# A change to a kernel

A Trainium2 kernel in raw Bass. Each change is traced through the code before it is run; then its result is given, and at the end why.

## The inputs

From the reference program:

~~~python
D_MODEL = 1024
BATCH = 1
SEQ = 512
DEPTH = 2
DEC_BATCH = 8
DEC_SEQ = 4
PAST_LEN = 256
PAGE_SIZE = 128
HEAD_DIM = 64
N_HEADS_A = 6
N_KV_A = 2
N_HEADS_B = 6
N_IDX_HEADS = 4
IDX_DIM = 64
TOPK_MAX = 256
POOL_WINDOWS = (2, 4, 8, 16)
N_POOL_GROUPS = 4
POOL_GROUP_DIM = 64
POOL_STATE = 15
WIDTH_A = N_HEADS_A * HEAD_DIM
WIDTH_KV_A = N_KV_A * HEAD_DIM
WIDTH_B = N_HEADS_B * HEAD_DIM
WIDTH_C = N_POOL_GROUPS * POOL_GROUP_DIM
MIX_WIDTH = WIDTH_A + WIDTH_B + WIDTH_C
IN_SPLITS = (WIDTH_A, WIDTH_KV_A, WIDTH_KV_A, N_IDX_HEADS * IDX_DIM, IDX_DIM, N_IDX_HEADS, WIDTH_B, WIDTH_B, WIDTH_B, WIDTH_C)
IN_WIDTH = sum(IN_SPLITS)
D_FF = 2816
CONV_WIDTH = 3
PLE_DIM = 256
ROPE_THETA = 10000.0
Q_BLOCK = 128
EPS = 1e-6
kernel_name = 'hybrid_dsa_stickbreak_pool_decoder_step'
~~~

The reference program's inputs, by name, type and shape:

~~~text
x_prompt: float32 [1, 512, 1024]
x_sample: float32 [8, 4, 1024]
cache_a_k: float32 [2, 20, 128, 2, 64]
cache_a_v: float32 [2, 20, 128, 2, 64]
cache_idx_k: float32 [2, 20, 128, 64]
cache_b_k: float32 [2, 20, 128, 6, 64]
cache_b_v: float32 [2, 20, 128, 6, 64]
state_pool: float32 [2, 8, 15, 256]
state_conv: float32 [2, 8, 2, 2816]
page_table: int32 [8, 2]
p_prompt: float32 [2, 1, 512, 256]
p_sample: float32 [2, 8, 4, 256]
g_attn: float32 [2, 1024]
w_in: float32 [2, 1024, 2372]
g_q_a: float32 [2, 64]
g_k_a: float32 [2, 64]
w_pool: float32 [2, 4, 64, 64]
pool_scale: float32 [2, 256]
w_out: float32 [2, 1024, 1024]
g_ffn: float32 [2, 1024]
w_up: float32 [2, 1024, 5632]
conv_w: float32 [2, 3, 2816]
conv_b: float32 [2, 2816]
w_down: float32 [2, 2816, 1024]
g_ple: float32 [2, 1024]
w_ple_gate: float32 [2, 1024, 1024]
w_ple_proj: float32 [2, 256, 1024]
~~~

## The kernel

This version passes the check below. Parts that the changes do not touch are left out, as marked.

~~~python
from contextlib import ExitStack
import concourse.bass as bass
import numpy as np
from concourse import mybir
F32 = mybir.dt.float32
F32R = mybir.dt.float32r
BF16 = mybir.dt.bfloat16
I32 = mybir.dt.int32
ALU = mybir.AluOpType
ACT = mybir.ActivationFunctionType
AX = mybir.AxisListType
P = 128
D = 1024
KD = D // P
LAYERS = 2
TP = 512
NB = 8
NS = 4
TS = NB * NS
T = TP + TS
HALF = T // 2
PAST = 256
PAGE = 128
NPAGES = NB * PAST // PAGE
NPOOL = NPAGES * 5 // 4
HD = 64
DFF = 2816
KF = DFF // P
PLE = 256
EPS = 1e-6
TOKW = [P, P, P, P, TS]
TILES = len(TOKW)
# ... lines 33 to 35 left out
U_IN, U_F, U_OUT, U_UP, U_DOWN, U_PROJ, U_GATE = 0, 12, 20, 28, 72, 96, 98
UNITS = 106
RAW, SPLIT = 4, 2
# ... lines 39 to 52 left out
ND = 960
V_ATTN, V_FFN, V_PLE, V_CW, V_CB, V_PS = 0, 8, 16, 24, 90, 112
NV = 114
# ... lines 56 to 98 left out
def build(nc, t_in, t_out):
    ctx = ExitStack()
    with ctx:
        def sb(name, shape, dt=F32, where=None):
            return (where or ctx).enter_context(nc.sbuf_tensor(name, shape, dt))
# ... lines 104 to 108 left out
        con_bf = sb("con_bf", [P, 4, P], BF16)
# ... lines 110 to 121 left out
        V = sb("V", [P, TILES, 512], F32, att)
        dcon = sb("dcon", [P, ND], F32, att)
# ... lines 124 to 182 left out
        IK = sb("IK", [P, NPAGES, HD], F32, dec)
# ... lines 184 to 186 left out
        st_d = sb("st_d", [96, 2, 4], F32, dec)
        bb_n = sb("bb_n", [TS, TS], BF16, dec)
        wic = sb("wic", [P, 1], F32, dec)
# ... lines 190 to 198 stand in the diff
        acc = sb("acc", [P, T], F32, ple)
        ple.close()
        edge = ExitStack()
        xy = sb("xy", [P, 5, D], F32, edge)
        mask = sb("mask", [P, 2 * P], F32, edge)
        edge.close()
        whole.close()
# ... lines 206 to 217 stand in the diff
        Cr = sb("Cr", [P, 2, T], F32, ffn)
        bH = sb("bH", [P, KD, T], F32R, ffn)
        bL = sb("bL", [P, KD, T], F32R, ffn)
        ffn.close()
        ps = ctx.enter_context(nc.psum_tensor("ps", [P, 8, 512], F32))
        per_layer = {}
        def sg(name, per=1):
# ... lines 225 to 231 stand in the diff
        w_ld = [sg(f"w_ld{s}", 0) for s in range(RAW)]
        w_hi, w_lo, w_used = sg("w_hi", UNITS), sg("w_lo", UNITS), sg("w_used", UNITS)
        vec_ld, vec_tr, vec_ev = sg("vec_ld", 6 * 16), sg("vec_tr"), sg("vec_ev")
        lay_ld = sg("lay_ld", 6 * 16)
        h_new = sg("h_new", 24)
        n_zero, n_sq, n_add, n_ss, n_rec = sg("n_zero", 3), sg("n_sq", 24), sg("n_add", 21), sg("n_ss", 3), sg("n_rec", 3)
        a_hi, a_lo = sg("a_hi", 24), sg("a_lo", 24)
# ... lines 239 to 259 left out
        ik_mm, ik_ev, ik_sc = sg("ik_mm", 2), sg("ik_ev", 2), sg("ik_sc", 1)
        kt_mm, kt_ev, kq_mm = sg("kt_mm", NPAGES), sg("kt_ev", NPAGES), sg("kq_mm", NPAGES)
# ... lines 262 to 264 left out
        vp_use, d_hi, d_lo = sg("vp_use", NPAGES), sg("d_hi", 2), sg("d_lo", 2)
        st_ld, st_tr, st_ev, g_zero = sg("st_ld", 16), sg("st_tr", 1), sg("st_ev", 1), sg("g_zero", 1)
        g_ev, g_pre, c_1, c_2, c_3 = sg("g_ev", KF), sg("g_pre", KF), sg("c_1", KF), sg("c_2", KF), sg("c_3", KF)
        s_g, s_r, s_mul = sg("s_g", KF), sg("s_r", KF), sg("s_mul", KF)
        v_mul, f_hi, f_lo, g_keep = sg("v_mul", KF), sg("f_hi", KF), sg("f_lo", KF), sg("g_keep", KF)
        p_ld, pp_tr, pp_hi, pp_lo = sg("p_ld", 32), sg("pp_tr", 1), sg("pp_hi", 3), sg("pp_lo", 3)
# ... lines 271 to 274 left out
        ident = con[:, C_ID:C_ID + P]
        ntri, nones, mean = con[:, C_NTRI:C_NTRI + P], con[:, C_NONE:C_NONE + P], con[:, C_ONE:C_ONE + P]
        eps, one = con[:, C_EPS:C_EPS + 1], con[:, C_1:C_1 + 1]
        id_bf, bb_bf, ba_bf = con_bf[:, 0, :], con_bf[:, 1, :], con_bf[:, 2, :]
        def hold(eng):
# ... lines 280 to 286 stand in the diff
        F_BANK = [1, 3, 5, 6, 6, 6, 6, 6]
        def act_at(of, f):
            return of[:, bass.ds(f, 1), :].rearrange("p o n -> p (o n)")
        def halves(ap2):
            return ap2.rearrange("p (h n) -> p h n", h=2)
        def psh(b):
            return ps[:, b:b + 2, 0:HALF]
# ... lines 294 to 297 left out
        def normed(i):
            return (aH, aL) if i % 3 == 0 else (bH, bL)
# ... lines 300 to 330 left out
        qim = a_tmp[:, :, :].rearrange("p a n -> p (a n)")[:, 0:NB * P].rearrange("p (b n) -> p b n", n=P)
        def k_page(pg):
            if pg == 0:
                return dcon[:, 0:512]
# ... lines 335 to 341 left out
                return VP[:, pg, :]
            return V[:, pg - 4, :] if pg < 8 else k_page(pg - 8)
        block = ctx.enter_context(nc.Block())
# ... lines 345 to 354 stand in the diff
                for name, row, n in (("g_attn", V_ATTN, KD), ("g_ffn", V_FFN, KD), ("g_ple", V_PLE, KD),
                                     ("conv_b", V_CB, KF), ("pool_scale", V_PS, 2)):
                    sp.dma_start(raw[row:row + n, :], t_in[name][L, :].rearrange("o (k p) -> (o k) p", p=P)).then_inc(vec_ld, 16)
                sp.dma_start(raw[V_CW:V_CW + 3 * KF, :], t_in["conv_w"][L, :, :].rearrange("o j (k p) -> (o j k) p", p=P)).then_inc(vec_ld, 16)
            for l in range(LAYERS):
                L = bass.ds(l, 1)
                def at(s, n):
                    return l * per_layer[s.name] + n
                def load_unit(u, i=0, per_turn=0):
                    sp.wait_ge(w_lo, at(w_lo, u + i * per_turn + 1))
                    hold(sp)
                    L = bass.ds(l + u // UNITS, 1)
                    slot = raw_slot(l, u)
                    raw = w_raw[slot]
                    u = u % UNITS
                    k8 = raw[:, :].rearrange("p (k n) -> p k n", k=8)
                    if u < U_F:
                        a, b = CHUNK[u // 4]
                        src = [(raw[:, :].rearrange("p (k n) -> p k n", k=2)[:, :, 0:b - a],
                                t_in["w_in"][L, 2 * P * (u % 4):2 * P * (u % 4 + 1), a:b].rearrange("o (k p) n -> p (o k) n", p=P))]
                    elif u < U_OUT:
                        c = F_COL[u - U_F]
                        src = [(k8, t_in["w_in"][L, :, c:c + P].rearrange("o (k p) n -> p (o k) n", p=P))]
                    elif u < U_UP:
                        m = u - U_OUT
                        w = t_in["w_out"][L, :, m * P:m * P + P]
                        src = [(k8[HD * n:HD * n + HD, 0:3, :],
                                w[:, 3 * HD * n:3 * HD * (n + 1), :].rearrange("o (j p) n -> p (o j) n", p=HD)) for n in range(2)]
                        src.append((k8[:, 3:8, :], w[:, 3 * P:, :].rearrange("o (k p) n -> p (o k) n", p=P)))
                    elif u < U_DOWN:
                        f2, val = (u - U_UP) // 2, (u - U_UP) % 2
                        cols = bass.ds(i * (P * per_turn // 2) + (f2 * P + val * DFF), P)
                        src = [(k8, t_in["w_up"][L, :, cols].rearrange("o (k p) n -> p (o k) n", p=P))]
                    elif u < U_PROJ:
# ... lines 389 to 391 left out
                        src = [(k8[:, 0:nk, :], t_in["w_down"][L, D * part_:D * part_ + nk * P, cols].rearrange("o (k p) n -> p (o k) n", p=P))]
                    elif u < U_GATE:
                        q = u - U_PROJ
                        src = [(raw[:, :].rearrange("p (k n) -> p k n", k=2),
                                t_in["w_ple_proj"][L, :, 512 * q:512 * q + 512].rearrange("o (k p) n -> p (o k) n", p=P))]
                    else:
                        cols = slice(P * (u - U_GATE), P * (u - U_GATE) + P)
                        src = [(k8, t_in["w_ple_gate"][L, :, cols].rearrange("o (k p) n -> p (o k) n", p=P))]
# ... lines 400 to 402 left out
                if l == 0:
                    for u in range(RAW):
                        load_unit(u)
                    sp.wait_ge(page_ld, 16)
                sp.wait_ge(h_new, at(h_new, KD))
                sp.dma_start(dcon[:], t_in["dcon"][:, 0:ND]).then_inc(lay_ld, 16)
                sp.dma_start(gains[:, 0, :], t_in["g_q_a"][L, :].rearrange("o d -> (o d)").partition_broadcast(P)).then_inc(lay_ld, 16)
                sp.dma_start(gains[:, 1, :], t_in["g_k_a"][L, :].rearrange("o d -> (o d)").partition_broadcast(P)).then_inc(lay_ld, 16)
                for m in range(2):
                    sp.dma_start(w_pool[:, m, :], t_in["w_pool"][L, 2 * m:2 * m + 2].rearrange("o h c d -> (o h c) d")).then_inc(lay_ld, 16)
                sp.dma_start(pst_tok[0:NB * 15, :], t_in["state_pool"][L].rearrange("o b r c -> (o b r) c")).then_inc(lay_ld, 16)
# ... lines 414 to 429 left out
                for pg in range(NPAGES):
                    r = page_number(pg)
                    sp.dma_start(IK[:, pg, :], t_in["cache_idx_k"][L, bass.ds(r, 1)].rearrange("o a p d -> (o a p) d")).then_inc(ik_ld, 16)
# ... lines 433 to 452 left out
                for pg in range(13, NPAGES):
# ... lines 454 to 463 left out
                    load_values(pg)
                for pg in range(8, NPAGES):
# ... lines 466 to 474 stand in the diff
                    load_unit(u)
# ... lines 476 to 488 stand in the diff
                sp.wait_ge(kv_out, at(kv_out, 10 * 16))
                hold(sp)
            for t in range(TILES):
                sp.wait_ge(y_ev, 2 * t + 2)
                if t < 4:
                    sp.dma_start(t_out["y_prompt"][0, P * t:P * t + P, :], xy[:, t, :]).then_inc(y_out, 16)
                else:
                    sp.dma_start(t_out["y_sample"].rearrange("b s d -> (b s) d"), xy[0:TS, 4, :]).then_inc(y_out, 16)
            sp.wait_ge(y_out, 16 * TILES)
        @block.gpsimd
        def _(pool):
            for l in range(LAYERS):
                L = bass.ds(l, 1)
                steps = Steps(l, POOL_STEPS)
                def at(s, n):
                    return l * per_layer[s.name] + n
                def store(name, t, inner, src, landed):
# ... lines 506 to 509 left out
                    pool.dma_start(to, src[0:TOKW[t]]).then_inc(landed, 16)
# ... lines 511 to 522 left out
                if l == 0:
                    pool.wait_ge(h_new, KD)
# ... lines 525 to 566 left out
                def pool_means(m):
# ... lines 568 to 575 left out
                    up, us = u_p[:, m, :], u_s[:, m, :, :]
                    def view(x):
                        return x[:, 0:UN], x[:, UN:].rearrange("p (b r) -> p b r", r=19)
                    src = (up, us)
                    for s in range(2 * m + 2):
# ... lines 581 to 588 left out
                        low, src = src, dst
                    for rows, s2 in ((slice(0, HD), low), (slice(HD, P), src)):
                        inv = con[rows, C_INVW + m:C_INVW + m + 1]
                        late, new = pooled[rows, m, 16:TP], pooled[rows, m, TP:].rearrange("p (b s) -> p b s", s=NS)
# ... lines 593 to 600 left out
                        ins = pool.tensor_tensor(pooled[rows, m, 0:16], first16[rows, :], up[rows, 15:31], ALU.subtract)
# ... lines 602 to 667 left out
        def _(act):
            for l in range(LAYERS):
                steps = Steps(l, ACT_STEPS)
                def at(s, n):
                    return l * per_layer[s.name] + n
                def copy(out, in_, scale=1.0):
                    return act.activation(out, in_, ACT.Copy, scale=scale)
                def split(u, i=0, per_turn=0):
# ... lines 676 to 680 left out
                    for a, b in cols:
                        ins = copy(w_H[u % SPLIT][:, a:b], w_raw[slot][:, a:b])
# ... lines 683 to 693 left out
                def root(i):
# ... lines 695 to 698 left out
                    for out, mean_sq, e in rows:
                        ins = act.activation(out, mean_sq, ACT.Ln, bias=e)
                    ins.then_inc(act_step, steps.step())
                    act.wait_ge(act_step, steps.value())
                    for out, mean_sq, e in rows:
                        ins = act.activation(out, out, ACT.Exp, scale=-0.5)
                    ins.then_inc(n_rec, 1)
                if l == 0:
                    act.wait_ge(vec_tr, 1)
                    for q in range(LAYERS):
                        ins = copy(vecT[q][:, :], ps[:, 2 + q, 0:NV])
# ... lines 710 to 729 left out
                def leave(c, t):
# ... lines 731 to 735 left out
                    src, r = ps[0:n, (5 * c + t) % 7, :], r_col[0:n, t:t + 1]
                    if c == 0:
                        if t == 0:
                            act.wait_ge(n_rec, at(n_rec, 1))
                        ins = copy(x_tok[0:n, t, :], src, r)
                    elif c == 1:
                        copy(V[0:n, t, 0:128], src[:, 0:128], r)
                        act.wait_ge(rope_ok, at(rope_ok, t + 1))
                        ins = copy(x_tok[0:n, t, 0:324], src[:, 128:452], r)
                    else:
                        ins = copy(V[0:n, t, 128:512], src[:, 0:384], r)
# ... lines 747 to 757 left out
                for m in range(2):
                    ins = copy(u_s[:, m, :, 0:15], ps[:, 7, 128 * m:128 * m + 120].rearrange("p (b r) -> p b r", r=15))
# ... lines 760 to 831 left out
                copy(aH[:, 5, 0:TP], ps[:, 5, :]).then_inc(b_hi, 1)
                keys_back(3)
                keys_back(4)
                def a_exp(u):
                    t, s = u // 3, u % 2
                    W = P * (t + 1)
# ... lines 838 to 844 left out
                def a_turned(u):
                    t, j = u // 3, u % 3
                    for n in range(2):
# ... lines 848 to 851 left out
                        copy(probT[:, 0:t + 1, n, j, :], ps[:, TURN_BANK[m % 3], 0:P * (t + 1)].rearrange("p (b q) -> p b q", q=P)).then_inc(pt_ev, 1)
                def a_hi_out(t):
                    act.wait_ge(o_mm, at(o_mm, t + 1))
                    copy(aH[:, 0:3, P * t:P * t + P], ps[:, 4, 0:384].rearrange("p (j q) -> p j q", q=P)).then_inc(o_hi, 1)
# ... lines 856 to 862 left out
                for q in range(2):
                    act.wait_ge(ik_mm, at(ik_mm, q + 1))
                    copy(KTi[:, 4 * q:4 * q + 4, :], ps[:, q, :].rearrange("p (b n) -> p b n", n=P)).then_inc(ik_ev, 1)
# ... lines 866 to 870 left out
                for pg in range(NPAGES):
                    act.wait_ge(kt_mm, at(kt_mm, pg + 1))
                    if pg >= 2:
                        act.wait_ge(kq_mm, at(kq_mm, pg - 1))
                    copy(KT[:, pg % 2, :], ps[:, 5 - pg % 2, :]).then_inc(kt_ev, 1)
                    if pg == 1:
                        act.wait_ge(ik_sc, at(ik_sc, 1))
# ... lines 878 to 891 left out
                act.activation(A_n[:, :], ps[0:TS, 0, 0:192], ACT.Exp).then_inc(d_A, 1)
                act.wait_ge(d_ptm, at(d_ptm, 1))
                for n in range(2):
# ... lines 895 to 908 stand in the diff
                    act.wait_ge(g_pre, at(g_pre, f + 1))
                    act.wait_ge(g_ev, at(g_ev, f + 1))
# ... lines 911 to 913 left out
                    act.wait_ge(g_keep, at(g_keep, f + 1))
                    act.activation(G[:, slot, 2:GW], Cv[:, slot, :], ACT.Sigmoid).then_inc(s_g, 1)
                    split(U_UP + uo + 3, i, per_turn)
                    act.wait_ge(v_mul, at(v_mul, f + 3))
                    copy(act_at(actH, f), a_tmp[:, slot, :]).then_inc(f_hi, 1)
                act.wait_ge(g_zero, at(g_zero, 1))
# ... lines 920 to 939 stand in the diff
                        if mm < 3:
                            act.wait_ge(pr_mm, at(pr_mm, 3 * q + mm + 1))
                        else:
                            act.wait_ge(w_used, at(w_used, U_PROJ + q + SPLIT + 1))
                        copy(halves(projT[:, m, :]), psh(PROJ_BANK[m % 3])).then_inc(pr_ev, 1)
                    split(U_PROJ + q + 2)
                    if q == 0:
                        root(2)
                for m in range(KD):
                    if m + 2 < KD or l + 1 < LAYERS:
# ... lines 950 to 952 left out
                    if m >= 1 and l + 1 < LAYERS:
                        norm_block(3, m - 1)
                if l + 1 < LAYERS:
                    norm_block(3, KD - 1)
                assert steps.n == ACT_STEPS, steps.n
        @block.vector
# ... lines 959 to 971 stand in the diff
                    dve.wait_ge(emb_tr, i + 1)
# ... lines 973 to 978 stand in the diff
                    return l * per_layer[s.name] + n
                def split(u, i=0, per_turn=0):
                    dve.wait_ge(w_hi, at(w_hi, u + i * per_turn + 1))
                    for a, b in unit_cols(u):
                        ins = dve.tensor_tensor(w_L[u % SPLIT][:, a:b], w_raw[raw_slot(l, u)][:, a:b],
                                                w_H[u % SPLIT][:, a:b].bitcast(F32), ALU.subtract)
                    ins.then_inc(w_lo, 1)
                def lo(out, full, hi):
                    return dve.tensor_tensor(out, full, hi.bitcast(F32), ALU.subtract)
# ... lines 988 to 1011 left out
                def rotate(t, heads, parts):
# ... lines 1013 to 1025 left out
                    for out, a0, a1, order in parts:
# ... lines 1027 to 1030 left out
                        ins = dve.tensor_tensor(out, i0, i1, ALU.add)
                    ins.then_inc(rope_ok, 1)
# ... lines 1033 to 1042 left out
                def weigh(t, e0, e1):
                    W = P * (t + 1)
                    sc = score_of(t)
                    for e in range(e0, e1):
                        n = 4 * (t - 1) + e
                        dve.wait_ge(i_relu, at(i_relu, n + 1))
                        if e == 0:
                            ins = dve.tensor_scalar(sc, relu_s[:, n % 2, 0:W], wi[:, t, 0:1], None, ALU.mult)
                        else:
                            dve.wait_ge(i_sc, at(i_sc, n))
                            ins = dve.scalar_tensor_tensor(sc, relu_s[:, n % 2, 0:W], wi[:, t, e:e + 1], sc, ALU.mult, ALU.add)
# ... lines 1054 to 1159 left out
                for m in range(2):
                    ins = dve.tensor_copy(u_c[:, m, :].rearrange("p (b r) -> p b r", r=15), u_s[:, m, :, NS:])
# ... lines 1162 to 1266 left out
                for n in range(2):
                    dve.wait_ge(d_hi, at(d_hi, n + 1))
                    lo(aL[:, 3 * n:3 * n + 3, TP:T], ps[:, 3 * n, 0:96].rearrange("p (j q) -> p j q", q=TS), aH[:, 3 * n:3 * n + 3, TP:T]).then_inc(d_lo, 1)
                for m in range(KD):
                    split(U_OUT + m + 2)
                    dve.wait_ge(w_used, at(w_used, U_OUT + m + SPLIT + 1))
                    dve.tensor_tensor(halves(hT[:, m, :]), halves(hT[:, m, :]), psh(2 * (m % 3)), ALU.add).then_inc(h_new, 1)
# ... lines 1274 to 1277 left out
                def ffn(slot, f, uo, i):
# ... lines 1279 to 1281 left out
                    dve.wait_ge(w_used, at(w_used, 2 * f + U_UP + SPLIT + 1))
# ... lines 1283 to 1285 left out
                    dve.tensor_tensor(g_s[:, :, 2:6], ps[:, b + 1, TP - HALF:HALF].rearrange("p (b s) -> p b s", s=NS),
                                      r_all[:, TP:T].rearrange("p (b s) -> p b s", s=NS), ALU.mult).then_inc(g_ev, 1)
# ... lines 1288 to 1291 left out
                    dve.scalar_tensor_tensor(Cv[:, slot, :], G[:, slot, 2:GW], vec_at(l, V_CW + 2 * KF, f), Cv[:, slot, :],
# ... lines 1293 to 1296 left out
                    dve.tensor_tensor(Cr[:, slot, TP:T].rearrange("p (b s) -> p b s", s=NS), Cr[:, slot, TP:T].rearrange("p (b s) -> p b s", s=NS),
                                      g_s[:, :, 2:6], ALU.mult).then_inc(s_mul, 1)
                    split(U_UP + uo + 3, i, 4)
                    dve.wait_ge(s_mul, at(s_mul, f + 1))
                    dve.wait_ge(w_used, at(w_used, 2 * f + U_UP + 1 + SPLIT + 1))
                    dve.tensor_tensor(halves(a_tmp[:, slot, :]), halves(Cr[:, slot, :]), psh(4 * slot + 2), ALU.mult).then_inc(v_mul, 1)
                    dve.wait_ge(f_hi, at(f_hi, f + 1))
                    lo(act_at(actL, f), a_tmp[:, slot, :], act_at(actH, f)).then_inc(f_lo, 1)
# ... lines 1305 to 1310 stand in the diff
                    dve.wait_ge(w_used, at(w_used, U_DOWN + 3 * m + 2 + SPLIT + 1))
# ... lines 1312 to 1329 stand in the diff
                    dve.tensor_copy(keep_tok[:, 512 * b:512 * b + w], ps[0:18, KEEP_BANK[b], 0:w]).then_inc(kp_ev, 1)
                split(U_PROJ + 2)
                split(U_PROJ + 3)
                dve.wait_ge(n_rec, at(n_rec, 3))
                for m in range(KD):
                    if m + 2 < KD or l + 1 < LAYERS:
                        split(U_GATE + m + 2)
                    dve.wait_ge(w_used, at(w_used, U_GATE + m + SPLIT + 1))
# ... lines 1338 to 1343 left out
                    dve.tensor_tensor(hT[:, m, :], hT[:, m, :], sig[:, m % 2, :], ALU.add).then_inc(h_new, 1)
                    if m >= 1 and l + 1 < LAYERS:
                        norm_low(3, m - 1)
                if l + 1 < LAYERS:
                    norm_low(3, KD - 1)
                assert steps.n == DVE_STEPS, steps.n
            for i in range(2 * TILES):
                t, b, n = i // 2, i % 2, TOKW[i // 2]
                dve.wait_ge(y_tr, i + 1)
                dve.tensor_copy(xy[0:n, t, 512 * b:512 * b + 512], ps[0:n, i % 8, :]).then_inc(y_ev, 1)
# ... lines 1354 to 1369 stand in the diff
                def tri_product(out, wh, wl, xh, xl, start, stop):
                    pe.matmul(out, wh, xh, start=start, stop=False)
                    pe.matmul(out, wh, xl, start=False, stop=False)
                    return pe.matmul(out, wl, xh, start=False, stop=stop)
                def dense(bank, u, blocks, xH, xL, first, last, c0=0, stride=P, norm_=None):
                    H, Lo = w_H[u % SPLIT], w_L[u % SPLIT]
                    for n, k in enumerate(blocks):
                        if norm_ is not None:
                            pe.wait_ge(a_lo, at(a_lo, 8 * norm_ + k + 1))
                        w = slice(c0 + stride * n, c0 + stride * n + P)
                        for half in range(2):
                            x = slice(HALF * half, HALF * half + HALF)
                            mm = tri_product(ps[:, bank + half, 0:HALF], H[:, w], Lo[:, w], xH[:, k, x], xL[:, k, x],
                                             first and n == 0, last and n == len(blocks) - 1)
                    return mm
                def square_sum(i):
                    of, last = squares(i), a_tmp[:, 1, :]
                    for n, x in enumerate((of[:, :], last)):
                        if n:
                            pe.wait_ge(n_sq, at(n_sq, 8 * i + 8))
                        else:
                            pe.wait_ge(n_add, at(n_add, 7 * i + 7))
                        for half in range(2):
                            mm = pe.matmul(ps[:, SUM_BANK[i] + half, 0:HALF], mean, x[:, HALF * half:HALF * half + HALF],
                                           start=n == 0, stop=n == 1, skip_group_check=True)
                        if i == 0:
                            for t in range(TILES):
                                mm = pe.matmul(ps[0:TOKW[t], 5, t:t + 1], x[:, P * t:P * t + TOKW[t]], mean[:, 0:1],
                                               start=n == 0 and t == 0, stop=n == 1, skip_group_check=True)
                    mm.then_inc(n_ss, 1)
                if l == 0:
                    pe.wait_ge(vec_ld, LAYERS * 6 * 16)
                    pe.wait_ge(h_new, KD)
# ... lines 1403 to 1425 left out
                for c in range(3):
                    w = CHUNK[c][1] - CHUNK[c][0]
                    for k in range(KD):
                        u = 4 * c + k // 2
                        pe.wait_ge(w_lo, at(w_lo, RAW + u + 1))
# ... lines 1431 to 1554 left out
                def a_logits(u):
                    t, j, s = u // 3, u % 3, u % 2
                    W = P * (t + 1)
# ... lines 1558 to 1620 left out
                def page_turn(pg):
# ... lines 1622 to 1624 left out
                    if pg >= 2:
                        pe.wait_ge(kt_ev, at(kt_ev, pg - 1))
# ... lines 1627 to 1629 left out
                    mm.then_inc(kt_mm, 1)
                def page_logits(pg):
                    b, p = pg // 2, pg % 2
                    kt = KT[:, pg % 2, :]
                    pe.wait_ge(kt_ev, at(kt_ev, pg + 1))
# ... lines 1635 to 1654 left out
                mm.then_inc(ik_sc, 1)
                pe.wait_ge(y_lo, at(y_lo, 2))
                for pg in range(NPAGES):
# ... lines 1658 to 1660 left out
                    if pg == 2:
                        pe.wait_ge(d_rel, at(d_rel, 1))
                        for e in range(4):
                            mm = pe.matmul(ps[0:TS, 6, 0:KEYS_S], ident[:, TS * e:TS * e + TS], rel_d[:, :], start=e == 0, stop=e == 3)
                        mm.then_inc(d_sum, 1)
                for n in range(2):
                    rows = slice(HD * n, HD * n + HD)
                    for j in range(3):
                        pe.matmul(ps[TS * j:TS * j + TS, 1 + n, PAST:KEYS_S], featT[rows, F_QA + j, TP:T], featT[rows, F_KA, TP:T],
                                  start=False, stop=True, skip_group_check=True)
                for j in range(3):
                    mm = pe.matmul(ps[0:TS, 0, 2 * TS * j:2 * TS * j + 2 * TS], featT[:, F_KB + j, TP:T], qbm[:, j, :, :],
# ... lines 1673 to 1675 left out
                mm.then_inc(d_new, 1)
                g = dict(start=False, stop=True, skip_group_check=True)
                pe.wait_ge(d_bias, at(d_bias, 1))
# ... lines 1679 to 1684 stand in the diff
                pe.matmul(z1, ntri, L1, **g)
                pe.matmul(z1, nones[0:TS, :], L_n[:, :], **g)
                pe.matmul(z0, ntri, L0, **g)
# ... lines 1688 to 1691 left out
                for n in range(2):
                    for p in range(2):
                        pe.transpose(ps[:, 5 + n, 96 * p:96 * p + 96], P_d[:, n, P * p:P * p + P], ident[0:96, 0:96])
                    mm = pe.transpose(ps[0:TS, 5 + n, 192:288], P_d[:, n, PAST:KEYS_S], ident[0:96, 0:96])
# ... lines 1696 to 1714 left out
                for pg in range(NPAGES):
                    b, p = pg // 2, pg % 2
                    v = v_page(pg)
                    for n in range(2):
# ... lines 1719 to 1724 stand in the diff
                    pe.wait_ge(w_lo, at(w_lo, RAW + u + 1))
# ... lines 1726 to 1754 stand in the diff
                        pe.wait_ge(w_lo, at(w_lo, RAW + u + 1))
                        if q == 0 and m >= 1:
                            pe.wait_ge(h_new, at(h_new, 2 * KD + m - 1))
                        if m == 0:
# ... lines 1759 to 1773 stand in the diff
                        mm = pe.transpose(ps[0:18, KEEP_BANK[b], P * (f % 4):P * (f % 4) + P], keepT[:, f, :], ident)
                    mm.then_inc(kp_tr, 1)
                pe.wait_ge(pp_lo, at(pp_lo, 3))
                for q in range(2):
                    u = U_PROJ + q
                    pe.wait_ge(w_lo, at(w_lo, RAW + u + 1))
                    for mm_ in range(4):
# ... lines 1781 to 1786 stand in the diff
                        mm.then_inc((w_used if mm_ == 3 else pr_mm), 1)
                    if q == 0:
                        square_sum(2)
                for m in range(KD):
                    u = U_GATE + m
                    pe.wait_ge(w_lo, at(w_lo, RAW + u + 1))
# ... lines 1793 to 1799 left out
                    dense(2 * (m % 3), u, range(KD), bH, bL, True, True, norm_=2 if m == 0 else None).then_inc(w_used, 1)
# ... lines 1801 to 1805 left out
            pe.wait_ge(h_new, KD + LAYERS * per_layer[h_new.name])
# ... lines 1807 to 1825 left out
def kernel(**inputs):
# ... lines 1827 to 1829 left out
    arrays, t_in, t_out = {}, {}, {}
    given = {name: np.ascontiguousarray(inputs[name]) for name in _INS}
    given["con"], given["dcon"] = shape_constants()
    for name, a in given.items():
        arrays[f"in_{name}"] = a
        t_in[name] = nc.dram_tensor(f"in_{name}", a.shape, mybir.dt.from_np(a.dtype), kind="ExternalInput").ap()
    for name, shape in _outputs():
        t_out[name] = nc.dram_tensor(f"out_{name}", shape, F32, kind="ExternalOutput").ap()
# ... lines 1838 to 1840 left out
~~~

## The check

Each version is built for the chip and then run in the instruction-level simulator with its race detector on. The run must end, and the outputs must be finite and agree with the reference within bounds. A version can fail by a data race, a semaphore race, a deadlock, NaN or inf, wrong values, a read of memory that it has not written, or a refusal by the build. The simulator fills memory that was never written with NaN and refuses most reads of bytes that still belong to an earlier tile.

## Change 1, to the kernel above

~~~diff
--- before.py
+++ after.py
@@ -190,9 +190,6 @@
         dec.close()
         att.close()
         ple = ExitStack()
-        p_tok = sb("p_tok", [P, TILES, PLE], F32, ple)
-        pH = sb("pH", [P, 2, T], F32R, ple)
-        pL = sb("pL", [P, 2, T], F32R, ple)
         projT = sb("projT", [P, KD, T], F32, ple)
         sig = sb("sig", [P, 2, T], F32, ple)
         keep_tok = sb("keep_tok", [2 + 2 * NB, DFF], F32, ple)
@@ -206,12 +203,17 @@
         ffn = ExitStack()
         actH = sb("actH", [P, KF, T], F32R, ffn)
         act_low = ExitStack()
-        sb("act_skip", [P, KF * T - DFF], F32, act_low)
+        sb("act_skip", [P, KF * T - DFF + 256], F32, act_low)
         st_tok = sb("st_tok", [2 * NB, DFF], F32, act_low)
         act_low.close()
         actL = sb("actL", [P, KF, T], F32R, ffn)
+        keepT = sb("keepT", [P, KF, 2 + 2 * NB], F32, ffn)
+        late = ExitStack()
+        p_tok = sb("p_tok", [P, TILES, PLE], F32, late)
+        pH = sb("pH", [P, 2, T], F32R, late)
+        pL = sb("pL", [P, 2, T], F32R, late)
+        late.close()
         stT = sb("stT", [P, KF, 2 * NB], F32, ffn)
-        keepT = sb("keepT", [P, KF, 2 + 2 * NB], F32, ffn)
         GW = 2 + TP + 6 * NB
         G = sb("G", [P, 2, GW], F32, ffn)
         Cv = sb("Cv", [P, 2, GW - 2], F32, ffn)
@@ -225,7 +227,8 @@
             s = ctx.enter_context(nc.semaphore(name))
             per_layer[s.name] = per
             return s
-        con_ld, x_ld, page_ld, con_cast = sg("con_ld"), sg("x_ld"), sg("page_ld"), sg("con_cast")
+        con_ld, page_ld, con_cast = sg("con_ld"), sg("page_ld"), sg("con_cast")
+        x_ld = [sg(f"x_ld{t}") for t in range(TILES)]
         emb_tr, y_tr, y_ev, y_out = sg("emb_tr"), sg("y_tr"), sg("y_ev"), sg("y_out")
         emb_ev = sg("emb_ev")
         unit_dmas = [3 if U_OUT <= u < U_UP else 1 for u in range(UNITS)]
@@ -280,7 +283,7 @@
             eng.sem_inc(held, 1)
         DOWN_BANK = [0, 4, 6, 4]
         SUM_BANK = [6, 6, 2]
-        PP_BANK, PROJ_BANK = [0, 1, 6], [0, 4, 6]
+        PP_BANK, PROJ_BANK = [2, 3, 1], [0, 4, 6]
         KEEP_BANK = [6, 7, 6, 7, 6, 7]
         SOFT_BANK = [0, 6]
         TURN_BANK = [2, 3, 5]
@@ -345,10 +348,11 @@
         @block.sync
         def _(sp):
             sp.dma_start(con[:], t_in["con"]).then_inc(con_ld, 16)
-            sp.dma_start(mask[:], t_in["dcon"][:, ND:]).then_inc(con_ld, 16)
+            for t in range(4):
+                sp.dma_start(xy[:, t, :], t_in["x_prompt"][0, P * t:P * t + P, :]).then_inc(x_ld[t], 16)
+            sp.dma_start(xy[0:TS, 4, :], t_in["x_sample"].rearrange("b s d -> (b s) d")).then_inc(x_ld[4], 16)
+            sp.dma_start(mask[:], t_in["dcon"][:, ND:]).then_inc(con_cast, 16)
             sp.dma_start(pages[:], t_in["page_table"].rearrange("b n -> (b n)").rearrange("(o n) -> o n", o=1)).then_inc(page_ld, 16)
-            sp.dma_start(xy[:, 0:4, :], t_in["x_prompt"].rearrange("o (t p) d -> p (o t) d", p=P)).then_inc(x_ld, 16)
-            sp.dma_start(xy[0:TS, 4, :], t_in["x_sample"].rearrange("b s d -> (b s) d")).then_inc(x_ld, 16)
             for l in range(LAYERS):
                 L = bass.ds(l, 1)
                 raw = vec_raw[l]
@@ -466,9 +470,9 @@
                     sp.wait_ge(kt_mm, at(kt_mm, pg - 7))
                     hold(sp)
                     load_values(pg)
-                sp.wait_ge(d_hi, at(d_hi, 2))
+                sp.wait_ge(ik_sc, at(ik_sc, 1))
                 hold(sp)
-                sp.wait_ge(d_lo, at(d_lo, 2))
+                sp.wait_ge(kt_mm, at(kt_mm, NPAGES))
                 hold(sp)
                 sp.dma_start(st_tok[:], t_in["state_conv"][L].rearrange("o b r c -> (o b r) c")).then_inc(st_ld, 16)
                 for u in range(U_OUT + RAW, U_UP):
@@ -476,13 +480,15 @@
                 with sp.Fori(0, KF // 2) as i:
                     for j in range(4):
                         load_unit(U_UP + j, i, 4)
-                for u in range(U_DOWN, U_PROJ + RAW):
+                for u in range(U_DOWN, U_DOWN + RAW):
                     load_unit(u)
-                sp.wait_ge(w_used, at(w_used, SPLIT + U_PROJ))
+                sp.wait_ge(s_mul, at(s_mul, KF))
+                hold(sp)
+                sp.wait_ge(g_keep, at(g_keep, KF))
                 hold(sp)
                 sp.dma_start(p_tok[:, 0:4, :], t_in["p_prompt"][L].rearrange("o b (t p) c -> p (o b t) c", p=P)).then_inc(p_ld, 16)
                 sp.dma_start(p_tok[0:TS, 4, :], t_in["p_sample"][L].rearrange("o b s c -> (o b s) c")).then_inc(p_ld, 16)
-                for u in range(U_PROJ + RAW, UNITS + (RAW if l + 1 < LAYERS else 0)):
+                for u in range(U_DOWN + RAW, UNITS + (RAW if l + 1 < LAYERS else 0)):
                     load_unit(u)
                 sp.wait_ge(kp_out, at(kp_out, 32))
                 hold(sp)
@@ -895,14 +901,14 @@
                     copy(PT_d[:, n, 0:2, :], ps[:, 5 + n, 0:192].rearrange("p (b q) -> p b q", q=96))
                     ins = copy(PT_d[0:TS, n, 2, :], ps[0:TS, 5 + n, 192:288])
                 ins.then_inc(d_pte, 1)
+                act.wait_ge(st_tr, at(st_tr, 1))
+                copy(stT[:, :, :], ps[:, 4, 0:KF * 2 * NB].rearrange("p (f b) -> p f b", b=2 * NB)).then_inc(st_ev, 1)
                 act.wait_ge(vp_use, at(vp_use, NPAGES))
                 for n in range(2):
                     copy(aH[:, 3 * n:3 * n + 3, TP:T], ps[:, 3 * n, 0:96].rearrange("p (j q) -> p j q", q=TS)).then_inc(d_hi, 1)
                 for m in range(KD):
                     split(U_OUT + m + 2)
                     norm_block(1, m)
-                act.wait_ge(st_tr, at(st_tr, 1))
-                copy(stT[:, :, :], ps[:, 5, 0:KF * 2 * NB].rearrange("p (f b) -> p f b", b=2 * NB)).then_inc(st_ev, 1)
                 root(1)
                 def ffn(slot, f, k, uo, i=0, per_turn=0):
                     split(U_UP + uo + 2, i, per_turn)
@@ -920,20 +926,22 @@
                 with act.Fori(0, KF // 2) as i:
                     for j in range(2):
                         ffn(j, 2 * i + j, j, 2 * j, i, 4)
+                def p_split():
+                    act.wait_ge(pp_tr, at(pp_tr, 1))
+                    for b in range(3):
+                        nt = 2 if b < 2 else 1
+                        src = ps[:, PP_BANK[b], 0:nt * 256].rearrange("p (t k q) -> p k t q", k=2, q=P)
+                        if b < 2:
+                            ins = copy(pH[:, :, 256 * b:256 * b + 256].rearrange("p k (t q) -> p k t q", q=P), src)
+                        else:
+                            ins = copy(pH[:, :, TP:T], ps[:, PP_BANK[b], 0:256].rearrange("p (k q) -> p k q", q=P)[:, :, 0:TS])
+                        ins.then_inc(pp_hi, 1)
                 for m in range(KD):
                     for q in range(3):
                         split(U_DOWN + 3 * m + q + 2)
                     norm_block(2, m)
-                act.wait_ge(pp_tr, at(pp_tr, 1))
-                for b in range(3):
-                    nt = 2 if b < 2 else 1
-                    n = nt * P if b < 2 else TS
-                    src = ps[:, PP_BANK[b], 0:nt * 256].rearrange("p (t k q) -> p k t q", k=2, q=P)
-                    if b < 2:
-                        ins = copy(pH[:, :, 256 * b:256 * b + 256].rearrange("p k (t q) -> p k t q", q=P), src)
-                    else:
-                        ins = copy(pH[:, :, TP:T], ps[:, PP_BANK[b], 0:256].rearrange("p (k q) -> p k q", q=P)[:, :, 0:TS])
-                    ins.then_inc(pp_hi, 1)
+                    if m == 5:
+                        p_split()
                 for q in range(2):
                     for mm in range(4):
                         m = 4 * q + mm
@@ -959,13 +967,11 @@
         def _(dve):
             dve.sem_inc(w_lo, RAW)
             dve.sem_inc(v_mul, 2)
-            dve.wait_ge(con_ld, 32)
+            dve.wait_ge(con_ld, 16)
             dve.tensor_copy(con_bf[:, 0, :], ident)
             for j in range(3):
                 dve.tensor_copy(id3_bf[:, TS * j:TS * j + TS], con[0:TS, C_ID:C_ID + TS])
             dve.tensor_scalar(con_bf[:, 3, :], ident, 0.0, None, ALU.mult)
-            dve.tensor_copy(con_bf[:, 1, :], mask[:, 0:P])
-            dve.tensor_copy(con_bf[:, 2, :], mask[:, P:2 * P]).then_inc(con_cast, 1)
             for t in range(TILES):
                 for b in range(2):
                     i, n = 2 * t + b, TOKW[t]
@@ -973,6 +979,9 @@
                     ins = dve.tensor_copy(hT[:, 4 * b:4 * b + 4, P * t:P * t + n],
                                           ps[:, i % 8, :].rearrange("p (k q) -> p k q", q=P)[:, :, 0:n])
                     ins.then_inc((emb_ev if i < 2 else h_new), 1)
+            dve.wait_ge(con_cast, 16)
+            dve.tensor_copy(con_bf[:, 1, :], mask[:, 0:P])
+            dve.tensor_copy(con_bf[:, 2, :], mask[:, P:2 * P]).then_inc(con_cast, 1)
             for l in range(LAYERS):
                 steps = Steps(l, DVE_STEPS)
                 def at(s, n):
@@ -1305,6 +1314,18 @@
                 with dve.Fori(0, KF // 2) as i:
                     for j in range(2):
                         ffn(j, 2 * i + j, 2 * j, i)
+                def p_low():
+                    for b in range(3):
+                        dve.wait_ge(pp_hi, at(pp_hi, b + 1))
+                        if b < 2:
+                            q = slice(256 * b, 256 * b + 256)
+                            for k in range(2):
+                                ins = lo(pL[:, k, q].rearrange("p (t q) -> p t q", q=P),
+                                         ps[:, PP_BANK[b], :].rearrange("p (t k q) -> p k t q", k=2, q=P)[:, k],
+                                         pH[:, k, q].rearrange("p (t q) -> p t q", q=P))
+                        else:
+                            ins = lo(pL[:, :, TP:T], ps[:, PP_BANK[b], 0:256].rearrange("p (k q) -> p k q", q=P)[:, :, 0:TS], pH[:, :, TP:T])
+                        ins.then_inc(pp_lo, 1)
                 for m in range(KD):
                     for q in range(3):
                         split(U_DOWN + 3 * m + q + 2)
@@ -1312,18 +1333,9 @@
                     dve.tensor_tensor(halves(hT[:, m, :]), halves(hT[:, m, :]), psh(DOWN_BANK[m % 4]), ALU.add).then_inc(h_new, 1)
                     if m >= 1:
                         norm_low(2, m - 1)
+                    if m == 6:
+                        p_low()
                 norm_low(2, KD - 1)
-                for b in range(3):
-                    dve.wait_ge(pp_hi, at(pp_hi, b + 1))
-                    if b < 2:
-                        q = slice(256 * b, 256 * b + 256)
-                        for k in range(2):
-                            ins = lo(pL[:, k, q].rearrange("p (t q) -> p t q", q=P),
-                                     ps[:, PP_BANK[b], :].rearrange("p (t k q) -> p k t q", k=2, q=P)[:, k],
-                                     pH[:, k, q].rearrange("p (t q) -> p t q", q=P))
-                    else:
-                        ins = lo(pL[:, :, TP:T], ps[:, PP_BANK[b], 0:256].rearrange("p (k q) -> p k q", q=P)[:, :, 0:TS], pH[:, :, TP:T])
-                    ins.then_inc(pp_lo, 1)
                 def keep_out(b):
                     dve.wait_ge(kp_tr, at(kp_tr, b + 1))
                     w = 512 if b < 5 else 256
@@ -1354,16 +1366,17 @@
         @block.tensor
         def _(pe):
             pe.sem_inc(w_used, SPLIT)
-            pe.wait_ge(con_ld, 32)
-            pe.wait_ge(x_ld, 32)
+            pe.wait_ge(con_ld, 16)
             for i in range(2 * TILES):
                 t, b, n = i // 2, i % 2, TOKW[i // 2]
+                if b == 0:
+                    pe.wait_ge(x_ld[t], 16)
                 if i >= 8:
                     pe.wait_ge(emb_ev, i - 7)
                 for k in range(4):
                     mm = pe.transpose(ps[:, i % 8, P * k:P * k + n], xy[0:n, t, P * (4 * b + k):P * (4 * b + k) + P], ident[0:n, 0:n])
                 mm.then_inc(emb_tr, 1)
-            pe.wait_ge(con_cast, 1)
+            pe.wait_ge(con_cast, 17)
             for l in range(LAYERS):
                 def at(s, n):
                     return l * per_layer[s.name] + n
@@ -1679,6 +1692,12 @@
                 for n in range(2):
                     mm = pe.matmul(ps[0:96, 1 + n, 0:KEYS_S], id3_bf[:, :], bias_d[:, :], **g)
                 mm.then_inc(d_log, 1)
+                pe.wait_ge(kt_ev, at(kt_ev, NPAGES))
+                pe.wait_ge(st_ld, at(st_ld, 16))
+                hold(pe)
+                for f in range(KF):
+                    mm = pe.transpose(ps[:, 4, 16 * f:16 * f + 16], st_tok[:, P * f:P * f + P], ident[0:16, 0:16])
+                mm.then_inc(st_tr, 1)
                 pe.wait_ge(d_sp, at(d_sp, 1))
                 L0, L1 = L_d[:, 0:192], L_d[:, 192:384]
                 z0, z1, zn = ps[:, 3, 0:192], ps[:, 3, 192:384], ps[0:TS, 0, 0:192]
@@ -1719,6 +1738,7 @@
                         out = ps[HD * n:HD * n + HD, 0, 0:96].rearrange("p (j b s) -> p j b s", b=NB, s=NS)[:, :, b, :]
                         mm = pe.matmul(out, v[:, HD * n:HD * n + HD], PT_d[:, n, p, :].rearrange("p (j b s) -> p j b s", b=NB, s=NS)[:, :, b, :], **g)
                     mm.then_inc(vp_use, 1)
+                pe.wait_ge(st_ev, at(st_ev, 1))
                 pe.wait_ge(d_lo, at(d_lo, 2))
                 for m in range(KD):
                     u = U_OUT + m
@@ -1726,29 +1746,24 @@
                     if m >= 3:
                         pe.wait_ge(h_new, at(h_new, KD + m - 2))
                     dense(2 * (m % 3), u, range(KD), aH, aL, True, True).then_inc(w_used, 1)
-                pe.wait_ge(st_ld, at(st_ld, 16))
-                pe.wait_ge(h_new, at(h_new, KD + 6))
-                hold(pe)
-                for f in range(KF):
-                    mm = pe.transpose(ps[:, 5, 16 * f:16 * f + 16], st_tok[:, P * f:P * f + P], ident[0:16, 0:16])
-                mm.then_inc(st_tr, 1)
-                square_sum(1)
-                pe.wait_ge(st_ev, at(st_ev, 1))
-                pe.wait_ge(h_new, at(h_new, KD + 7))
-                hold(pe)
-                with pe.Fori(0, KF // 2) as i:
+                def up(i, first=False):
                     for j in range(4):
                         n = 4 * i + j
                         pe.wait_ge(w_lo, at(w_lo, RAW + U_UP + n + 1))
-                        if j % 2 == 0:
+                        if j % 2 == 0 and not first:
                             pe.wait_ge(v_mul, at(v_mul, 2 * i + j // 2 + 1))
-                        if j == 3:
+                        if j == 3 and first:
                             pe.wait_ge(n_rec, at(n_rec, 2))
-                        dense(2 * j, j, range(KD), bH, bL, True, True, norm_=1 if j == 0 else None).then_inc(w_used, 1)
+                        if first and j < 3:
+                            pe.wait_ge(h_new, at(h_new, KD + (7, 8, 8)[j]))
+                        dense(2 * j, j, range(KD), bH, bL, True, True, norm_=1 if first and j == 0 else None).then_inc(w_used, 1)
+                        if first and j == 0:
+                            square_sum(1)
+                up(0, True)
+                with pe.Fori(1, KF // 2) as i:
+                    up(i)
                 pe.wait_ge(v_mul, at(v_mul, KF - 2 + 3))
                 hold(pe)
-                for b in range(2, 4):
-                    pe.matmul(ps[:, b, 0:HALF], con_bf[:, 3, :], con_bf[:, :, :].rearrange("p a n -> p (a n)")[:, 0:HALF], start=True, stop=True)
                 for m in range(KD):
                     for q in range(3):
                         u = U_DOWN + 3 * m + q
@@ -1759,15 +1774,16 @@
                             hold(pe)
                             pe.wait_ge(f_lo, at(f_lo, 8 * q + DOWN_K[q]))
                         dense(DOWN_BANK[m % 4], u, range(8 * q, 8 * q + DOWN_K[q]), actH, actL, q == 0, q == 2).then_inc(w_used, 1)
-                pe.wait_ge(p_ld, at(p_ld, 32))
-                pe.wait_ge(h_new, at(h_new, 3 * KD - 1))
-                hold(pe)
-                for t in range(TILES):
-                    n = TOKW[t]
-                    for k in range(2):
-                        c = 256 * (t % 2) + P * k
-                        mm = pe.transpose(ps[:, PP_BANK[t // 2], c:c + n], p_tok[0:n, t, P * k:P * k + P], ident[0:n, 0:n])
-                mm.then_inc(pp_tr, 1)
+                    if m == 5:
+                        pe.wait_ge(p_ld, at(p_ld, 32))
+                        pe.wait_ge(v_mul, at(v_mul, KF + 2))
+                        hold(pe)
+                        for t in range(TILES):
+                            n = TOKW[t]
+                            for k in range(2):
+                                c = 256 * (t % 2) + P * k
+                                mm = pe.transpose(ps[:, PP_BANK[t // 2], c:c + n], p_tok[0:n, t, P * k:P * k + P], ident[0:n, 0:n])
+                        mm.then_inc(pp_tr, 1)
                 pe.wait_ge(g_keep, at(g_keep, KF))
                 def keep_turn(b):
                     for f in range(4 * b, min(4 * b + 4, KF)):
@@ -1781,6 +1797,8 @@
                         m = 4 * q + mm_
                         if m >= 3:
                             pe.wait_ge(pr_ev, at(pr_ev, m - 2))
+                        elif m == 0:
+                            pe.wait_ge(h_new, at(h_new, 3 * KD - 1))
                         elif m == 1:
                             pe.wait_ge(h_new, at(h_new, 3 * KD))
                         mm = dense(PROJ_BANK[m % 3], u, range(2), pH, pL, True, True, c0=P * mm_, stride=512)
~~~

### Trace

1. Hunks in order.
- Allocation: `p_tok`, `pH`, `pL` leave `ple` for `late`, placed after `keepT`. `act_skip` grows by 256. `keepT` now precedes `stT`.
- `x_ld` becomes five semaphores, and the mask load counts on `con_cast`.
- `PP_BANK` becomes [2, 3, 1].
- SP: `xy` loads by tile. `st_tok` waits for `ik_sc` and `kt_mm`. `p_tok` waits for `s_mul` and `g_keep`.
- ACT: the `stT` copy moves up, to bank 4. `p_split` runs at m == 5.
- DVE: mask casts follow the embedding copies. `p_low` runs at m == 6.
- PE: per-tile waits, `con_cast` 17, early `st_tok` transposes, a peeled `up(0, True)`, no dummy matmuls on banks 2 and 3, p transposes after m == 5, and a moved `h_new` wait.

2. Startup counts. `con_ld` now ends at 16, and the printed waits on it ask for 16. `con_cast` gets 16 from the mask DMA and 1 from DVE, whose own `wait_ge(con_cast, 16)` stands before that increment. Value 16 on DVE can come only from the full DMA, and 17 on PE needs both. By the Trainium skill (DMA: Bandwidth & Descriptors) only the full 16 means all data landed, and both waits respect that. Each `x_ld[t]` has one DMA and one threshold. Tile 4 reads only `xy[0:TS, 4]`, which is what its DMA writes.

3. Could something overwrite `mask` before the late cast? The eighth `h_new` increment precedes the two mask copies on DVE. SP waits `h_new` at KD and then loads `dcon`, `gains`, `w_pool`, `pst_tok`; Pool also passes `h_new` KD. `xy` takes 5120 words and `mask` the next 256 of the edge region. PE-fed writers are behind `con_cast` 17, but those DMAs are not. Whether one lands on words 5120 to 5375 depends on omitted allocations. This stays an open exposure, with no overlap shown.

4. Allocation in words. `actH` is 22*544 = 11968. `act_skip` is 11968-2816+256 = 9408, so `st_tok` covers 9408 to 12224 from the start of `actL`: the end of `actL` and 256 words of `keepT`. Both are written from FFN results, after PE has passed `st_ev`, so the transposes are done. `late` covers 1280+1088+1088 = 3456 words over `stT` 352, `G` 1124, `Cv` 1120, `Cr` 1088, total 3684. It stays inside them and does not reach `bH`. The rest of `ple` moves down 3456 words, within its former span; `keepT` moves down only 352, so a former gap to `keep_tok` does not close.

5. Is `p_tok` loaded too soon? It covers `stT` and `G` up to word 1280. `s_mul` at KF follows the gate products that read `G`, and `g_keep` at KF follows the keep copies. `pH` covers the end of `G` and most of `Cv`, `pL` the end of `Cv` and part of `Cr`. Their writes follow `pp_tr`, behind `v_mul` KF+2, which is the last product given the initial 2. Every old reader is finished.

6. `st_tok` transposes. SP has `ik_sc` and all sixteen `kt_mm`, which PE issues before them, so no cycle arises. Page 15 uses bank 5-1 = 4, and `kt_ev` 16 says ACT has read it. The transposes write 352 fp32 columns of bank 4. `out` uses banks 0 and 3, and the P_d turns use 5 and 6. Out-projection m = 2 returns to banks 4 and 5, after `st_ev`. ACT waits for `st_tr` after `d_pte`, while PE issued it before `d_sp`: no cycle. Which decode buffers lie under `st_tok` and `stT` is left out; the new waits name finished users of pages and index keys.

7. Peeled up loop. j = 0 uses banks 0 and 1, last read by out m = 6: `h_new` KD+7. j = 1 uses 2 and 3, last read by m = 7: KD+8. j = 2 uses 4 and 5, from m = 5. j = 3 uses 6 and 7, holding `square_sum(1)`, and waits `n_rec` 2. ACT splits U_UP and U_UP+1 before `root(1)`, so j = 0 and the sum go ahead without the root. j = 2 needs U_UP+2, split after the root, whose sum is already issued. For i = 1, j = 0 waits v_mul 3, meaning f = 0 is done; at i = 10, j = 2 waits 22, meaning f = 19. The skipped first waits, 1 and 2, were met by the initial increment, or in layer 1 by KF+2.

8. p transposes after down m = 5. Banks 2 and 3 are released by `v_mul` KF+2. Bank 1 belongs to down m = 4, whose pair is 0 and 1. Is DVE's read of m = 4 complete? The wait before m = 5 is `h_new` 2*KD+4, covering adds 0 to 3 only. But m = 5, q = 2 uses unit U_DOWN+17, whose `w_lo` comes from DVE's split in iteration 5, after add 4. The Trainium skill (TensorE: Matmul & The Clock Gate) calls DVE strict FIFO, and its VectorE page says the next op starts only once the pipe empties. That add is therefore finished before unit 17's increment. Thus bank 1 is free.

9. Progress there. ACT has split unit 19 before `p_split`, PE needs only 17, and of the U_DOWN loads `p_ld` needs only the four before it. Loading U_DOWN+3 needs unit U_DOWN-1 split, which the FFN loop does. DVE's add m = 6 needs unit 20, split by ACT after `p_split`; `pp_tr` does not need it. PE m = 6 and 7 use banks 6, 7 and 4, 5, away from 1 to 3.

10. Projection. `pp_lo` 3 frees banks 1 to 3 for proj m = 0 and `square_sum(2)`. m = 0 also waits `h_new` 3*KD-1; m = 1 waits 3*KD, covering down m = 7 on 4 and 5, and m = 2 on 6 and 7 follows. The sum starts with `start=True`, so the removed dummy matmuls supply no data. In bank 1 tile 4 writes columns 0 to 31 and 128 to 159, exactly those that `p_split` and `p_low` read.

11. Weighing. No printed line gives a failure. The riskiest new access is the transpose into bank 1, closed by `w_lo` for unit U_DOWN+17. The remaining risk is aliasing in omitted allocations: the late `mask` read first, then the earlier `st_tok` and `stT` writes. Either would be a data race. The forecast is a pass, with that reserve.

Verdict before the run: it passes the check (chance of passing: 68 in 100).

### Result

The version passed the check. It also gave the right result on a Trainium2 chip.

## Why change 1 passed

A near version failed with a data race:

~~~text
PsumBankConflict: PSUM bank conflict (core 0): PE WRITE(ps) and the earlier DVE READ(ps) both use PSUM bank 0, partitions 0-31, and nothing orders them: the earlier instruction is DVE instruction #400 and engine PE is only synchronized with DVE instructions through #399.
Prior Instruction I-5812 : DVE TensorTensor wait:S[w_used]>=29 out=[dt.float32@hT_set+3264:[[4352, 128], [1, 544]]] in=[dt.float32@hT_set+3264:[[4352, 128], [1, 544]], dt.float32@ps_set:[[4096, 128], [512, 2], [1, 272]]] op=AluOpType.add  update:S[h_new]++1
[cut]
~~~

From that version to this one:

~~~diff
--- before.py
+++ after.py
@@ -1756,5 +1756,5 @@
                             pe.wait_ge(n_rec, at(n_rec, 2))
                         if first and j < 3:
-                            pe.wait_ge(h_new, at(h_new, KD + (6, 7, 8)[j]))
+                            pe.wait_ge(h_new, at(h_new, KD + (7, 8, 8)[j]))
                         dense(2 * j, j, range(KD), bH, bL, True, True, norm_=1 if first and j == 0 else None).then_inc(w_used, 1)
                         if first and j == 0:
~~~

The up projection's first trip is peeled as `up(0, True)`, and the old blanket waits `h_new` KD+6 and KD+7 ahead of the loop are gone. Its j = 0 dense writes banks 0 and 1. Out-projection block m uses banks 2*(m%3), so m = 6 was their last user and DVE's add for m = 6 their last reader. Embedding gives KD increments and adds 0 to 6 give seven more, so only KD+7 covers that read. The line `(7, 8, 8)[j]` supplies it.

No other printed wait before j = 0 does. The `w_lo` of U_UP is posted by `split(U_OUT + m + 2)` at m = 6, which stands before that add.

The near version had `(6, 7, 8)[j]`. Its message names the pair: a PE write and a DVE add on bank 0. The add has `w_used>=29`, which is U_OUT+6+SPLIT+1 = 20+6+2+1, and `hT_set+3264`, which is 6*544, so it is block 6. PE was synchronized only through #399, one instruction short.

The same shift left j = 1 (banks 2 and 3, last read for m = 7) with KD+7 instead of KD+8. The shown part of the message does not name that pair, and it need not be a second fault: the j = 0 dense waits `a_lo` for all eight blocks of norm 1 before j = 1 is issued, and block 7's low part probably follows that add, though `norm_low` is left out.

The rule comes from the message; the Trainium skill's page "PSUM — Partial Sum Buffer" likewise says two engines on one bank and quadrant must be kept apart.

The trace in hindsight. The forecast was right. Step 7 decided it: "last read by out m = 6: `h_new` KD+7" is exactly the count the near version lacked, and KD+8 for j = 1 recounts too. Step 11 ranked the bank 1 transposes as riskiest; the near run shows that the peeled loop's threshold was as fragile. Step 8's chain recounts (unit 17, split in iteration 5), but it leaves out the VectorE page's statement that a next op which is not held starts earlier. Step 3 on `mask` and step 6 on `st_tok` and `stT` rested on omitted allocations. The pass settles for the simulator that no conflict was found there; the chip result was right, which alone does not prove that no race exists.

To carry over. When a blanket wait before a loop is split into per-bank waits in a peeled first trip, find for each bank pair the last block that used it, count its reader's increment, and check whether any other wait is posted after that read.
